# A change to a kernel

A Trainium2 kernel in raw Bass. Each change is traced through the code before it is run; then its result is given, and at the end why.

## The inputs

From the reference program:

~~~python
D_MODEL = 1024
BATCH = 1
SEQ = 512
DEPTH = 1
PLE_DIM = 256
M_HEADS = 4
M_HEAD_DIM = 128
M_WIDTH = M_HEADS * M_HEAD_DIM
M_CONV = 4
M_CHUNK = 64
DA_HEADS = 4
DA_HEAD_DIM = 64
DA_V_DIM = 2 * DA_HEAD_DIM
DA_QK_WIDTH = DA_HEADS * 2 * DA_HEAD_DIM
DA_WIDTH = DA_HEADS * DA_V_DIM
Q_BLOCK = 128
REL_BUCKETS = 32
REL_MAX_DIST = 128
D_FF = 2816
FFN_CONV = 3
N_BRANCHES = 2
EPS = 1e-6
NEG_BIG = -1e30
SPLITS = (M_WIDTH, M_WIDTH, M_WIDTH, M_WIDTH, M_HEADS, M_HEADS,
          DA_QK_WIDTH, DA_QK_WIDTH, DA_WIDTH, N_BRANCHES * D_MODEL)
IN_COLS = sum(SPLITS)
_first_inputs = first_inputs
DEPTH_2 = 2
N_MIXERS = 3
BLOCK = 128
NORM_EPS = 1e-6
SB_HEADS = 16
SB_HEAD_DIM = 64
SB_WIDTH = SB_HEADS * SB_HEAD_DIM
MLA_HEADS = 8
MLA_NOPE_DIM = 128
MLA_ROPE_DIM = 64
MLA_QK_DIM = MLA_NOPE_DIM + MLA_ROPE_DIM
MLA_V_DIM = 128
MLA_Q_RANK = 256
MLA_KV_RANK = 128
MLA_WIDTH = MLA_HEADS * MLA_V_DIM
ROPE_THETA = 10000.0
SWA_HEADS = 16
SWA_KV_HEADS = 4
SWA_HEAD_DIM = 64
H_A = 8
def setup_inputs(seed=0):
    out = dict(first_inputs(seed))
    for name, value in second_inputs(seed + 1).items():
        if name != "x":
            out[name + "_2"] = value
    for name, value in third_inputs(seed + 2).items():
        if name != "x":
            out[name + "_3"] = value
    return out
def setup_inputs(seed=0):
    import zlib
    import numpy as np
    out = dict(_drawn_inputs(seed))
    spreads = {}
    factors = {'m_conv_b': 7.518,
     'norm_ple_g': 8.0,
     'l0_norm_2': 8.0,
     'l1_norm_2': 8.0,
     'l1_q_a_norm_2': 8.0,
     'l1_kv_a_norm_2': 8.0,
     'l1_q_head_norm_2': 8.0,
     'l1_k_head_norm_2': 8.0,
     'norm_post_g_3': 23.424,
     'b_ada_3': 8.0,
     'norm_pre_g_3': 8.0,
     'sgu_ln_g_3': 6.527,
     'sgu_ln_b_3': 6.444,
     'sgu_b_3': 6.519,
     'fox_b_f_3': 3.939,
     'gnorm_a_g_3': 5.737,
     'gnorm_b_g_3': 5.94}
    for name, (base, spread) in spreads.items():
        noise = np.random.default_rng([zlib.crc32(name.encode()), seed]).standard_normal(out[name].shape)
        drawn = base * np.exp(spread * noise) if base else spread * noise
        out[name] = __import__('jax').numpy.asarray(drawn.astype(out[name].dtype))
    for name, factor in factors.items():
        out[name] = (out[name] * factor).astype(out[name].dtype)
    return out
~~~

## The kernel

This version passes the check below. Parts that the changes do not touch are left out, as marked.

~~~python
from contextlib import ExitStack
import numpy as np
import concourse.bass as bass
from concourse import mybir
F32 = mybir.dt.float32
F32R = mybir.dt.float32r
ALU = mybir.AluOpType
ACT = mybir.ActivationFunctionType
AX = mybir.AxisListType
P = 128
S = 512
D = 1024
DT = D // P
NQ = S // P
# ... lines 15 to 43 left out
def offsets(cols):
    at, out = 0, {}
    for name, n in cols.items():
        out[name] = at
        at += n
    return out, at
# ... lines 50 to 54 left out
G_PLE = G_FFN1 + 3 * CH
G_PGATE = G_PLE + 1
G_SBG = G_PGATE + 4
G_SBV, G_SBQK, G_OUT2 = G_SBG + 4, G_SBG + 8, G_SBG + 16
G_LAT = G_OUT2 + 4
# ... lines 60 to 66 stand in the diff
SHIFT_BANKS = ((2, 6), (4, 6, 7), (6, 7))
# ... lines 68 to 73 stand in the diff
NPANEL = G_FFN3 + 3 * CH
ARENA_N = 17472
def build(nc, x_in, p_in, par_in, con_in, hot_in, rows_in, sguw_in, w_in, ada_in, rel_tmp, out, stage):
    with ExitStack() as ctx:
        def sb(name, shape, dt=F32):
            return ctx.enter_context(nc.sbuf_tensor(name, shape, dt))
        sems = {}
        def sem(name):
            if name not in sems:
                sems[name] = ctx.enter_context(nc.semaphore(name))
            return sems[name]
        X = sb("X", [P, DT, S])
        HH = sb("HH", [P, DT, S], F32R)
        HL = sb("HL", [P, DT, S], F32R)
        YH = sb("YH", [P, DT, S], F32R)
        YL = sb("YL", [P, DT, S], F32R)
# ... lines 90 to 97 left out
        MOD = sb("MOD", [P, 72])
        COLS = sb("COLS", [P, 64])
        SHIFT = sb("SHIFT", [P, 48], F32R)
        ARENA = sb("ARENA", [P, ARENA_N])
        PS = ctx.enter_context(nc.psum_tensor("PS", [P, 8, S], F32))
# ... lines 103 to 111 left out
        LAT = 5
# ... lines 113 to 126 left out
        ACC2, FIRST, SQ, ACC1, NT, NRS = a(S), a(S), a.tiles(3), a(S), a.tiles(3), a(S)
# ... lines 128 to 149 left out
        GS, MIX, MT = a.tiles(4), a.tiles(8), a.tiles(2)
# ... lines 151 to 174 left out
        UG, VGT, FV = a.tiles(4), a.tiles(NQ, 512), a.tiles(NQ, 512)
# ... lines 176 to 183 left out
        def psb(b, rows=slice(0, P)):
            return PS[rows, b, :]
        @block.sync
        def _(sp):
            sp.dma_start(PAR[:, :], par_in).then_inc(sem("par_dma"), 16)
            sp.dma_start(WT[0][:, 0:PANEL // 2], w_in[0][:, 0:PANEL // 2]).then_inc(sem("w_dma0"), 16)
            for q in range(4):
                sp.dma_start(X[:, 2 * q:2 * q + 2, :], x_in[:, 2 * q:2 * q + 2, :]).then_inc(sem(f"x_dma{q}"), 16)
# ... lines 192 to 211 left out
            def store():
                for k in range(DT):
# ... lines 214 to 217 left out
                    sp.dma_start(out[:, k, :], X[:, k, :]).then_inc(sem("out_dma"), 16)
# ... lines 219 to 230 left out
        def _(pool):
# ... lines 232 to 244 left out
        def _(pe):
# ... lines 246 to 248 left out
            def open_panel(g):
                pe.wait_ge(sem("w_lo"), g + 1)
                return g
            def open_pieces(g):
                pe.wait_ge(sem("w_hi"), g + 1)
                opened.update(g=g, piece=0)
                return g
# ... lines 256 to 263 left out
            def take():
                t = tiles[0]
                tiles[0] += 1
                b = t % 2
                if t >= 2:
                    pe.wait_ge(sem(f"a_free{b}"), t // 2)
                return b
            def exact3(o, w, r, first, last, part=None):
                i0 = nc.tensor.matmul(o, w[0], r[0], start=first, stop=False, skip_group_check=True)
                if part and part[2]:
                    piece(part[0], part[1])
                nc.tensor.matmul(o, w[0], r[1], start=False, stop=False, skip_group_check=True)
                if part and not part[2]:
                    piece(part[0], part[1])
                i2 = nc.tensor.matmul(o, w[1], r[0], start=False, stop=last, skip_group_check=True)
                return i0, i2
            def wtile(s, kt, ncol, k, c0, c1, base=0):
                w = lambda t: t[s][:, base + k * ncol + c0:base + k * ncol + c1]
                return w(WH), w(WL)
            def used(g, i0):
                if not (isinstance(g, int) and g == 0):
                    i0.then_inc(sem("w_used"), 1)
            def feature_tiles(g, s, kt, ncol, rh, rl, cols, base=0, first_of_panel=True, bank=None, done="a_done"):
                for j, c in enumerate(cols):
                    b = take() if bank is None else bank(j)
                    for k in range(kt):
                        if kt == DT:
                            h_tile(k)
                        i0, i2 = exact3(psb(b), wtile(s, kt, ncol, k, c, c + P, base), (rh(k), rl(k)), k == 0, k == kt - 1,
# ... lines 293 to 295 left out
                    i2.then_inc(sem(done), 1)
            def token_tiles(g, s, kt, ncol, width, nt):
                per = S // width
                for t0 in range(0, NQ, per):
                    for c in range(0, ncol, width):
                        b = take()
                        for q in range(per):
                            tok = slice(P * (t0 + q), P * (t0 + q + 1))
                            for k in range(kt):
                                h_tile(k)
                                i0, i2 = exact3(PS[:, b, q * width:(q + 1) * width], (nt[0][:, k, tok], nt[1][:, k, tok]),
# ... lines 307 to 310 left out
                        i2.then_inc(sem("a_done"), 1)
            h_hi, h_lo = (lambda k: HH[:, k, :]), (lambda k: HL[:, k, :])
            y_hi, y_lo = (lambda k: YH[:, k, :]), (lambda k: YL[:, k, :])
            def square(k):
                pe.wait_ge(sem("sq_ready"), n["sq"] + k + 1)
                i = nc.tensor.matmul(psb(3), ONES, SQP[:, k, :], start=k == 0, stop=k == DT - 1, skip_group_check=True)
                if k == DT - 1:
                    i.then_inc(sem("ms_ready"), 1)
                    n["sq"] += DT
            def post_sum(bank, meanwhile):
                n["sq"] += DT
                n["acc"] += POST_ACC
                n["post"] = n.get("post", 0) + 1
                pe.wait_ge(sem("sq_acc"), n["acc"])
                for k in range(POST_ACC, DT):
                    if k > POST_ACC:
                        pe.wait_ge(sem("sq_ready"), n["sq"] - DT + k + 1)
                    part = SQ[:, (k - 1) % 3, :] if k > POST_ACC else ACC1
                    for t in range(NQ):
                        m = nc.tensor.matmul(PS[:, bank + t, 0:1], part[:, P * t:P * (t + 1)], ONES[:, 0:1], start=k == POST_ACC,
                                             stop=k == DT - 1, skip_group_check=True)
                m.then_inc(sem("ms_ready"), 1)
# ... lines 333 to 345 stand in the diff
                n["sq"] += DT
                n["acc"] += DT - 1
                if second:
                    pe.wait_ge(sem("sq_acc2"), DT - 1)
                    nc.tensor.matmul(psb(2), ONES, ACC2, start=True, stop=True)
# ... lines 351 to 355 left out
            def raw_tile(g, c, b, src=(HH, HL), ncol=256, opens=False, sums=None, last=False, shift=None, warm=0):
                s = g % 2
                if shift is not None:
                    shift_sums(g, c, *shift)
                keep_warm(psb(b), warm)
                for k in range(DT):
                    h_tile(k)
                    w = wtile(s, DT, ncol, k, c, c + P)
                    i0 = nc.tensor.matmul(psb(b), w[0], src[0][:, k, :], start=k == 0, stop=False, skip_group_check=True)
                    i1 = nc.tensor.matmul(psb(b), w[0], src[1][:, k, :], start=False, stop=False, skip_group_check=True)
                    piece(g, k * ncol + c + P)
                    i2 = nc.tensor.matmul(psb(b), w[1], src[0][:, k, :], start=False, stop=k == DT - 1, skip_group_check=True)
                    if opens and k == 0:
                        used(g, i0)
                    if last and k:
                        i1.then_inc(sem("raw_used"), 1)
                    if sums == "tiles":
                        if g == G_IF and k == 0:
                            pe.wait_ge(sem("ones_dma"), 16)
                        square(k)
                    if sums in ("one", "two") and k == 5:
                        norm_sum(sums == "two")
                i2.then_inc(sem("a_done"), 1)
# ... lines 379 to 382 left out
            def h_tile(k):
                if n["pending"]:
                    pe.wait_ge(sem("h_ready"), n["h"] + k + 1)
                    if k == DT - 1:
                        n["pending"] = False
                        n["h"] += DT
            def panel_h(g):
                open_pieces(g)
                feature_tiles(g, g % 2, 8, 256, h_hi, h_lo, (0, P))
            def v_panel(g):
                open_pieces(g)
                token_tiles(g, g % 2, 8, 256, 256, (HH, HL))
            def out_gemm(g0, src, ready):
                for g in range(g0, g0 + 4):
                    open_pieces(g)
                    for c in (0, P):
                        b = take()
                        for k in range(DT):
                            if g == g0 and c == 0:
                                pe.wait_ge(sem(ready), k + 1)
                            i0, i2 = exact3(psb(b), wtile(g % 2, 8, 256, k, c, c + P), (src[0][:, k, :], src[1][:, k, :]), k == 0, k == DT - 1,
# ... lines 404 to 406 left out
                        i2.then_inc(sem("a_done"), 1)
            def keep_warm(o, count):
                for _ in range(count):
                    nc.tensor.matmul(o, IDENT_R, CONR[:, 0:S], start=True, stop=True, skip_group_check=True)
            def out_step(g, src, ready, c, b, k):
                pe.wait_ge(sem(ready), k + 1)
                i0, i2 = exact3(psb(b), wtile(g % 2, 8, 256, k, c, c + P), (src[0][:, k, :], src[1][:, k, :]), k == 0, k == DT - 1)
                if c == 0 and k == 0:
                    used(g, i0)
                if k == DT - 1:
                    i2.then_inc(sem("a_done"), 1)
            def ahead_steps(g, c, b, k0, k1, frees=False):
                for k in range(k0, k1):
                    i0, i2 = exact3(psb(b), wtile(g % 2, 8, 256, k, c, c + P), (YH[:, k, :], YL[:, k, :]), k == 0, k == DT - 1,
# ... lines 421 to 423 left out
                if k1 == DT:
                    i2.then_inc(sem("ahead_done"), 1)
            fresh_h()
            open_panel(G_IF)
            raw_tile(G_IF, 0, take(), ncol=P, opens=True, sums="tiles")
# ... lines 429 to 472 left out
            def vd_tile(q, half):
# ... lines 474 to 477 left out
                for t in range(2):
                    tok = slice(P * (2 * half + t), P * (2 * half + t + 1))
                    for k in range(DT):
                        i0, i2 = exact3(PS[:, b, 256 * t:256 * t + 256], (HH[:, k, tok], HL[:, k, tok]), wtile(g % 2, 8, 256, k, 0, 256),
# ... lines 482 to 484 left out
                i2.then_inc(sem("a_done"), 1)
# ... lines 486 to 511 left out
            def da_panel(v):
# ... lines 513 to 516 left out
                for step in range(DA_STEPS[i], DA_STEPS[i + 1]):
# ... lines 518 to 522 left out
                    i0, i2 = exact3(psb(dq["b"]), wtile(g % 2, 8, 256, k, P * c, P * c + P), (h_hi(k), h_lo(k)), k == 0, k == DT - 1)
                    if step == 0:
                        used(g, i0)
                    if k == DT - 1:
                        i2.then_inc(sem("a_done"), 1)
            def da_score(v):
# ... lines 529 to 533 left out
                for c in range(2):
                    r = slice(64 * c, 64 * c + 64)
                    m = nc.tensor.matmul(PS[:, b + c, 0:w], QB_[r, h % 2, P * j:w], KB_[r, h % 2, 0:w], start=True, stop=False,
                                         skip_group_check=True)
                pe.wait_ge(sem("dbias_ready"), h + 1)
                o = 512 * (h % 2) + 384 - P * j
                for c in range(2):
                    for part in (LBH, LBL):
                        m = nc.tensor.matmul(PS[:, b + c, 0:w], FLIP_R, part[:, o:o + w], start=False, stop=part is LBL,
                                             skip_group_check=True)
# ... lines 544 to 554 left out
            def da_squares(h):
                b = take()
                pe.wait_ge(sem("dsq_ready"), h + 1)
                nc.tensor.matmul(psb(b), ONES, SQB_, start=True, stop=True).then_inc(sem("a_done"), 1)
            def merge_steps(mb, c, k0, k1):
# ... lines 560 to 563 left out
                for k in range(k0, k1):
                    i0, i2 = exact3(psb(mb[c]), wtile(G_MERGE % 2, 8, 256, k, c, c + P), (h_hi(k), h_lo(k)), k == 0, k == DT - 1,
# ... lines 566 to 568 left out
                if k1 == DT:
                    i2.then_inc(sem("a_done"), 1)
# ... lines 571 to 607 left out
            def ffn(g0, sums="one", shift=None, raws=2, src=(HH, HL)):
                t0 = tiles[0]
                def up(c, par_g):
                    raw = isinstance(c, int) and c == 0
                    for q in range(4):
# ... lines 613 to 621 left out
                            raw_tile(g, P * (q % 2), b, src, opens=q % 2 == 0 and (q > 0 or sums != "tiles"), sums=None if q else sums,
                                     last=src[0] is HH and q == raws - 1,
                                     shift=None if shift is None or (sums == "tiles" and not q) else (shift, SHIFT_BANKS[shift][q]),
                                     warm=WARM if sums == "tiles" and not q else 0)
# ... lines 626 to 628 left out
                        for k in range(8):
                            h_tile(k)
                            i0, i2 = exact3(psb(b), wtile(s, 8, 256, k, P * (q % 2), P * (q % 2) + P), (h_hi(k), h_lo(k)), k == 0, k == 7)
                            if q % 2 == 0 and k == 0:
                                used(g, i0)
                        i2.then_inc(sem("a_done"), 1)
                down0 = n.get("down", 0)
                b0 = (8 * CH + 4) * (down0 // CH)
                def down(c, s, last=False):
# ... lines 638 to 640 left out
                    for j in range(8):
                        b = 4 + j % 4
                        pe.wait_ge(sem("b_read"), b0 + 8 * c + j + 1)
                        for k in range(2):
                            i0, i2 = exact3(psb(b), wtile(s, 2, D, k, P * j, P * j + P), (YH[:, 4 * last + k, :], YL[:, 4 * last + k, :]), k == 0, k == 1)
                            if j == 0 and k == 0:
                                used(g, i0)
                        i2.then_inc(sem("b_done"), 1)
# ... lines 649 to 676 left out
            for p in range(SB_PAIRS):
                pe.wait_ge(sem("sqk_ready"), 2 * (p + 1))
                for i in (1, 3, 2, 0):
                    if p and i == 0:
                        pe.wait_ge(sem("so_read"), p)
                    for e in range(2):
                        b0, r = 2 + 3 * e, slice(64 * e, 64 * e + 64)
                        z = PSF[:, S * b0 + ZOFF[i]:S * b0 + ZOFF[i] + BLK[i]]
                        nc.tensor.matmul(z, SK_[r, p % 2, P * i:P * (i + 1)], SQ_[r, p % 2, P * i:S], start=i != 3, stop=False,
                                         skip_group_check=True)
# ... lines 687 to 715 left out
                if p < SB_PAIRS - 1:
                    for k in range(5, 8):
                        i0, i2 = exact3(psb(bk), wtile(g % 2, 8, 256, k, P, 2 * P), (h_hi(k), h_lo(k)), False, k == 7)
                    i2.then_inc(sem("a_done"), 1)
# ... lines 720 to 743 left out
            for k0, k1 in ((0, 2), (2, 3)):
# ... lines 745 to 747 left out
                m.then_inc(sem("a_done"), 1)
            for g in range(G_MLG + 1, G_MLG + 4):
                raw_panel(g)
            def mla_v(t0, t1):
                s = G_MLV % 2
                for t in range(t0, t1):
                    for c in range(2):
                        b = take()
                        i0, i2 = exact3(psb(b), (YH[:, LAT + 2, P * t:P * (t + 1)], YL[:, LAT + 2, P * t:P * (t + 1)]),
# ... lines 757 to 760 left out
                        i2.then_inc(sem("a_done"), 1)
# ... lines 762 to 771 left out
            def mla_sums(h):
# ... lines 773 to 778 left out
                m.then_inc(sem("a_done"), 1)
            def mla_spread(h):
                b = take()
                pe.wait_ge(sem("hdiag_ready"), h + 1)
                for t in range(NQ):
                    m = nc.tensor.matmul(PS[:, b, P * t:P * (t + 1)], ONES, RK[:, P * t:P * (t + 1)], start=True, stop=True,
                                         skip_group_check=True)
                m.then_inc(sem("a_done"), 1)
# ... lines 787 to 839 left out
                    mla_spread(h + 1)
            mla_values(n["att"] - 1)
            out_gemm(G_OUT3, (YH, YL), "mly_ready")
            ffn(G_FFN2, shift=0)
            def shift_ahead(g, m):
# ... lines 845 to 859 stand in the diff
            pe.wait_ge(sem("ln_ready"), NQ)
            pe.wait_ge(sem("sgw_ready"), 1)
            for q in range(4):
                b = take()
                for t in range(NQ):
                    for e in range(2):
                        hd = 2 * q + e
                        m = nc.tensor.matmul(PS[64 * e:64 * e + 64, b, P * t:P * (t + 1)], VGT[:, t, 64 * hd:64 * hd + 64], SGW[:, hd, :],
                                             start=True, stop=True, skip_group_check=True)
                m.then_inc(sem("a_done"), 1)
            fq = dict(b=0)
            def fox_panel(v):
# ... lines 872 to 874 left out
                g = G_FQK + p
                for step in range(FOX_STEPS[i], FOX_STEPS[i + 1]):
# ... lines 877 to 881 left out
                    i0, i2 = exact3(psb(fq["b"]), wtile(g % 2, 8, 256, k, P * c, P * c + P), (h_hi(k), h_lo(k)), k == 0, k == DT - 1)
                    if step == 0:
                        used(g, i0)
                    if k == DT - 1:
                        i2.then_inc(sem("a_done"), 1)
            def fox_score(v):
# ... lines 888 to 894 left out
                nc.tensor.matmul(o, LBH[:, S + w:S + w + 1].to_broadcast([P, P]), LBH[:, k], start=False, stop=False,
                                 skip_group_check=True)
                nc.tensor.matmul(o[:, q], IDENT_R, NEGM_R, start=False, stop=True, skip_group_check=True).then_inc(sem("s_ready"), 1)
# ... lines 898 to 917 left out
            for v in range(FOX_TILES):
# ... lines 919 to 922 left out
                if v == 6:
                    gate_sums(0, range(4), take()).then_inc(sem("a_done"), 1)
# ... lines 925 to 954 left out
            ffn(G_FFN3, sums="tiles", shift=2)
# ... lines 956 to 966 left out
        def _(act):
            n = dict(nt=0, ms=0, acc=0, ru=0, rr=0, att=0, x=0)
            tiles = [0]
            def f(o, i, fn, **kw):
                return nc.scalar.activation(o, i, fn, **kw)
# ... lines 972 to 976 left out
            def next_panel(g):
                if g + 1 < n_panels:
                    high(g + 1, (g + 1) % 2)
            def take():
                t = tiles[0]
                tiles[0] += 1
                act.wait_ge(sem("a_done"), t + 1)
                return t % 2
            def skip(k):
                tiles[0] += k
            def free(i, b):
                i.then_inc(sem(f"a_free{b}"), 1)
# ... lines 989 to 993 left out
            def square(src, k):
                if k >= 4:
                    act.wait_ge(sem("sq_acc"), n["acc"] + k - 3)
                f(SQ[:, (k - 1) % 3, :] if k else ACC1, src[:, k, :], ACT.Square).then_inc(sem("sq_ready"), 1)
# ... lines 998 to 1002 left out
            def squares(src, k0=0, k1=DT):
                for k in range(k0, k1):
                    fresh(k)
                    square(src, k)
            def raw(gain, k0=0, k1=DT, dst=HH):
                for k in range(k0, k1):
                    fresh(k)
                    f(dst[:, k, :], X[:, k, :], ACT.Copy, scale=gain(k)).then_inc(sem("hh_ready"), 1)
                    square(X, k)
# ... lines 1012 to 1021 stand in the diff
                f(COLS[:, 31:32], par("eps"), ACT.Sqrt)
            def root():
                act.wait_ge(sem("ms_ready"), n["ms"])
                f(NRS, psb(3), ACT.Sqrt, scale=1.0 / D, bias=par("eps")).then_inc(sem("root_ready"), 1)
            def take_raw():
                n["rr"] += 1
# ... lines 1028 to 1035 stand in the diff
                            act.wait_ge(sem("raw_used"), n["ru"] + k + 1)
                        else:
                            act.wait_ge(sem("a_done"), last + 1)
                    if shift is None:
                        i = nc.scalar.copy(HH[:, k, :], NT[:, k % 3, :])
                    else:
                        i = f(HH[:, k, :], NT[:, k % 3, :], ACT.Identity, bias=shift(k))
                    i.then_inc(sem("hh_ready"), 1)
                    if k == 5 and meanwhile:
                        meanwhile()
                n["nt"] += DT
                if last is not None:
                    n["ru"] += DT - 1
            def out_gemm(g0, gain, ahead=False):
# ... lines 1050 to 1059 left out
            def v_panel(g, dst, c0):
                next_panel(g)
                for q in range(2):
                    b = take()
                    free(nc.scalar.copy(dst[:, 2 * q:2 * q + 2, c0:c0 + 256], PS[:, b, :].rearrange("p (t n) -> p t n", t=2)), b)
            def gate_panel(g, dst, fn):
                next_panel(g)
                for q in range(2):
                    b = take()
                    free(f(dst[q], psb(b), fn), b)
# ... lines 1070 to 1072 left out
            for k in range(DT):
# ... lines 1074 to 1076 left out
                f(HH[:, k, :], X[:, k, :], ACT.Copy, scale=par("norm_mix", k)).then_inc(sem("hh_ready"), 1)
                f(SQP[:, k, :], X[:, k, :], ACT.Square).then_inc(sem("sq_ready"), 1)
# ... lines 1079 to 1093 left out
            f(LROW[4][0:4, :], LROW[4][0:4, :], ACT.Ln, bias=1.0).then_inc(sem("lf_ready"), 1)
# ... lines 1095 to 1156 left out
            def qk_copy(g, Q, K, w, name, scale=1.0):
                next_panel(g)
                for dst, sc in ((Q, scale), (K, 1.0)):
                    b = take()
                    f(dst[:, w % 2, :], psb(b), ACT.Copy, scale=sc).then_inc(sem(f"a_free{b}"), 1)
# ... lines 1162 to 1255 left out
            def ffn(g0, conv, shift=None, opened=False):
# ... lines 1257 to 1259 left out
                def mid(c):
                    for q in range(2):
                        if conv:
                            act.wait_ge(sem("cv_ready"), v0 + 2 * c + q + 1)
                            f(GE[:, q, :], CV[:, 2 + q, :], ACT.Gelu_apprx_tanh).then_inc(sem("ge_ready"), 1)
                        else:
                            act.wait_ge(sem("a_done"), t0 + 4 * c + q + 1)
# ... lines 1267 to 1327 left out
            def raw_final(k):
                fresh(k)
                f(YH[:, k, :], X[:, k, :], ACT.Copy, scale=COLS[:, 32 + k:33 + k]).then_inc(sem("hh_ready"), 1)
# ... lines 1331 to 1333 left out
                f(SQ2[:, (k - 1) % 2, :] if k else ACC2, X[:, k, :], ACT.Square, scale=par("norm_final", k)).then_inc(sem("sq_ready2"), 1)
# ... lines 1335 to 1349 left out
            f(NRS, NRS, ACT.Sqrt, scale=1.0 / D, bias=par("eps2")).then_inc(sem("root_ready"), 1)
            f(FIRST, psb(3), ACT.Sqrt, scale=1.0 / D, bias=par("eps")).then_inc(sem("first_ready"), 1)
# ... lines 1352 to 1365 left out
            for p in range(SB_PAIRS):
# ... lines 1367 to 1373 left out
                for e in range(2):
                    f(AZ[e], AZ[e], ACT.Ln, bias=1.0).then_inc(sem("sln_ready"), 1)
# ... lines 1376 to 1440 left out
            def mla_exp(v):
# ... lines 1442 to 1446 left out
                f(PB[:, v % 2, 0:P * (j + 1)], PS[:, 2 + v % 2, 0:P * (j + 1)], ACT.Exp, scale=COLS[:, c:c + 1],
                  bias=COLS[:, 16 + j:17 + j], accum_out=COLS[:, j:j + 1]).then_inc(sem("pe_exp"), 1)
# ... lines 1449 to 1459 left out
            for v in range(n["att"]):
# ... lines 1461 to 1464 left out
                if j == 1 and h + 1 < MLA_HEADS:
                    skip(1)
# ... lines 1467 to 1472 left out
                act.wait_ge(sem("ptr_ready"), v + 1)
                nc.scalar.copy(PT[:, v % 2, 0:P * (j + 1)], PS[:, 4 + v % 2, 0:P * (j + 1)]).then_inc(sem("pt_ready"), 1)
                if j == 0 and h + 1 < MLA_HEADS:
                    mla_root(h + 1)
            out_gemm(G_OUT3, lambda k: MOD[:, 8 + k:9 + k])
# ... lines 1478 to 1494 stand in the diff
            act.wait_ge(sem("fz_ready"), 1)
            f(NCUM[0:8, :], NCUM[0:8, :], ACT.Exp, scale=-1.0)
            act.drain()
            f(NCUM[0:8, :], NCUM[0:8, :], ACT.Ln, bias=1.0).then_inc(sem("fl_ready"), 1)
            for q in range(2):
                if q:
                    next_panel(G_VG + 1)
                for e in range(2):
                    b = take()
# ... lines 1504 to 1511 stand in the diff
                v_panel(G_FV + q, FV, 256 * q)
            qk_copy(G_FQK, FQ, FK, 0, "fqk_ready")
            skip(4)
            def fox_panel(v):
                p, i = (v + 1) // 8 + 1, (v + 1) % 8
                if p >= FOX_HEADS // 2:
                    return
                if i == 0:
                    next_panel(G_FQK + p)
# ... lines 1521 to 1525 left out
            def fox_exp(v):
# ... lines 1527 to 1529 left out
                f(PB_[:, v % 2, 0:P * (j + 1)], PS[:, 2 + v % 2, 0:P * (j + 1)], ACT.Exp, scale=FOX_D ** -0.5,
                  bias=COLS[:, 16 + j:17 + j], accum_out=COLS[:, j:j + 1]).then_inc(sem("pe_exp"), 1)
# ... lines 1532 to 1565 left out
            for k in range(4):
                act.wait_ge(sem("gn_ready"), k + 1)
                nc.scalar.copy(YH[:, 4 + k, :], YB[:, k, :]).then_inc(sem("gh_ready"), 1)
# ... lines 1569 to 1583 left out
            for k in range(LAST):
                act.wait_ge(sem("last_added"), k + 1)
                nc.scalar.copy(X[:, k, :], psb(LAST_BANKS[k])).then_inc(sem("x_added"), 1)
        @block.vector
        def _(dve):
# ... lines 1589 to 1591 left out
            def take():
                t = tiles[0]
                tiles[0] += 1
                dve.wait_ge(sem("a_done"), t + 1)
                return t % 2
            def skip(k):
                tiles[0] += k
            def free(i, b):
                i.then_inc(sem(f"a_free{b}"), 1)
# ... lines 1601 to 1605 left out
            def scale(name=True):
                b = take()
                i = tt(psb(b), psb(b), NRS, ALU.mult)
                if name:
                    i.then_inc(sem("raw_ready"), 1)
                return b
            def raw_lo(k, gain, dst=(HH, HL)):
                dve.wait_ge(sem("hh_ready"), n["hh"] + k + 1)
                stt(out=dst[1][:, k, :], in0=X[:, k, :], scalar=gain(k), in1=dst[0][:, k, :].bitcast(F32),
                    op0=ALU.mult, op1=ALU.subtract).then_inc(sem("h_ready"), 1)
            def accumulate(k):
                dve.wait_ge(sem("sq_ready"), n["sq"] + k + 1)
                if k:
                    tt(ACC1, ACC1, SQ[:, (k - 1) % 3, :], ALU.add).then_inc(sem("sq_acc"), 1)
            def normalise(gain, shift=None, meanwhile=None):
                for k in range(DT + 2):
                    if k < DT:
                        if k >= 3:
                            dve.drain()
                        stt(out=NT[:, k % 3, :], in0=X[:, k, :], scalar=gain(k), in1=NRS, op0=ALU.mult, op1=ALU.mult)\
                            .then_inc(sem("nt_ready"), 1)
                    if k >= 2:
                        j = k - 2
                        dve.wait_ge(sem("hh_ready"), n["hh"] + j + 1)
                        hh = HH[:, j, :].bitcast(F32)
                        if shift is None:
                            i = tt(HL[:, j, :], NT[:, j % 3, :], hh, ALU.subtract)
                        else:
                            i = stt(out=HL[:, j, :], in0=NT[:, j % 3, :], scalar=shift(j), in1=hh, op0=ALU.add, op1=ALU.subtract)
                        i.then_inc(sem("h_ready"), 1)
                        if j == 3 and meanwhile:
                            meanwhile()
                n["hh"] += DT
            def new():
                dve.drain().then_inc(sem("x_new"), 1)
            def split(src, k, done=None):
# ... lines 1642 to 1644 left out
                if done:
                    i.then_inc(sem(done), 1)
# ... lines 1647 to 1727 left out
            def m_arg(h):
                dve.wait_ge(sem("mb_ready"), h + 1)
                for i in range(NQ):
                    ts(ARG[h % 2][:, OFF[i]:OFF[i] + BLK[i]], PS[:, 2, P * i:S], COLS[:, 32 + 4 * i + h:33 + 4 * i + h], 0.0,
                       ALU.add, ALU.min).then_inc(sem("arg_ready"), 1)
# ... lines 1733 to 1829 left out
            def da_scale(v):
# ... lines 1831 to 1841 left out
                stt(out=AJ[:, j % 2, 0:w], in0=SS[:, p + 1, 0:w], scalar=r1, in1=AJ[:, j % 2, 0:w],
                    op0=ALU.mult, op1=ALU.add).then_inc(sem("aj_ready"), 1)
# ... lines 1844 to 1880 left out
            def mix_split(k):
                nc.vector.tensor_copy(HH[:, k, :], MIX[:, k, :])
                dve.drain()
                tt(HL[:, k, :], MIX[:, k, :], HH[:, k, :].bitcast(F32), ALU.subtract).then_inc(sem("mix_ready"), 1)
# ... lines 1885 to 1918 left out
            def ffn(gain, shift, conv_on, dst, m=0):
# ... lines 1920 to 1926 left out
                def raw_gate(q):
                    dve.wait_ge(sem("a_done"), t0 + q + 1)
# ... lines 1929 to 1931 left out
                    tt(psb(b), psb(b), NRS, ALU.mult).then_inc(sem("raw_ready"), 1)
                def up(c, q0=0, q1=4):
                    if conv_on:
                        for q in range(q0, q1):
                            b = (t0 + q) % 2
                            dve.wait_ge(sem("a_done"), t0 + 4 * c + q + 1)
# ... lines 1938 to 1945 left out
                    else:
                        dve.drain()
                        for q in range(2):
                            dve.wait_ge(sem("a_done"), t0 + 4 * c + 2 + q + 1)
# ... lines 1950 to 1969 left out
                def down(c, last=False, early=False):
                    after = (lambda k: par("norm_ple", k)) if conv_on else None
                    for j in range(8):
                        dve.wait_ge(sem("b_done"), 8 * (down0 + c) + j + 1)
                        tt(dst[:, j, :], psb(4 + j % 4), dst[:, j, :], ALU.add).then_inc(sem("b_read"), 1)
# ... lines 1975 to 2024 left out
            def accumulate2(k):
                dve.wait_ge(sem("sq_ready2"), k + 1)
                if k:
                    tt(ACC2, ACC2, SQ2[:, (k - 1) % 2, :], ALU.add).then_inc(sem("sq_acc2"), 1)
# ... lines 2029 to 2032 left out
            for k in range(8):
# ... lines 2034 to 2037 left out
                tt(X[:, k, :], X[:, k, :], PSG[:, k % 2, :], ALU.add).then_inc(sem("pg_used"), 1)
# ... lines 2039 to 2080 left out
            i.then_inc(sem("shift_ready"), 1)
# ... lines 2082 to 2145 left out
            def mla_squares(h):
                tt(SQR[0:64, 0:3:2, :], SQR[0:64, 0:3:2, :], SQR[0:64, 1:4:2, :], ALU.add).then_inc(sem("hc_ready"), 1)
# ... lines 2148 to 2176 left out
            def mla_out(h, ahead):
# ... lines 2178 to 2184 left out
                if h >= 0:
                    dve.drain()
                    tt(YL[:, h, :], LG[:, h, :], YH[:, h, :].bitcast(F32), ALU.subtract).then_inc(sem("mly_ready"), 1)
# ... lines 2188 to 2199 left out
            for v in range(NQ * MLA_HEADS):
# ... lines 2201 to 2208 left out
                if j == 2 and h + 2 < MLA_HEADS:
                    skip(2)
# ... lines 2211 to 2217 left out
            add_out(lambda k: MOD[:, 8 + k:9 + k])
            def mod(s, kind):
                return lambda k: MOD[:, 24 * s + 8 * kind + k:24 * s + 8 * kind + k + 1]
            def post_factor():
                n["root"] += 1
                n["post"] = n.get("post", 0) + 1
                dve.wait_ge(sem("root_ready"), n["root"])
                nc.vector.reciprocal(COLS[:, 44:48], COLS[:, 40:44])
                dve.drain()
# ... lines 2227 to 2239 stand in the diff
                        dve.drain().then_inc(sem("x_new"), 1)
                n["hh"] += DT
                n["sq"] += DT
            def last_post(s):
                post_factor()
                for k in range(DT):
                    i = stt(out=ACC[:, k, :], in0=ACC[:, k, :], scalar=mod(s, 2)(k), in1=psb(5), op0=ALU.mult, op1=ALU.mult)
                    if k < LAST:
                        i.then_inc(sem("last_norm"), 1)
                    else:
# ... lines 2250 to 2269 stand in the diff
            nc.vector.memset(YB[0:8, 0, :], 1.0)
            dve.wait_ge(sem("fl_ready"), 1)
            dve.drain()
            tt(z, z, NCUM[0:8, :], ALU.subtract)
            dve.drain()
            nc.vector.tensor_tensor_scan(NCUM[0:8, :], YB[0:8, 0, :], z, 0.0, ALU.mult, ALU.add)
# ... lines 2276 to 2280 left out
            tt(LBH[:, S:S + 8], CON[:, ident:ident + 8], CON[:, ident + 32:ident + 40], ALU.add)
# ... lines 2282 to 2301 left out
            for t in range(NQ):
                ts(VGT[:, t, :], VGT[:, t, :], STAT[:, 24 + 2 * t:25 + 2 * t], STAT[:, 44 + t:45 + t], ALU.subtract, ALU.mult)
            dve.drain()
            for t in range(NQ):
                tt(VGT[:, t, :], VGT[:, t, :], LNB[:, 0, :], ALU.mult)
# ... lines 2307 to 2313 stand in the diff
                free(tt(YA[:, q, :].rearrange("p (t i) -> p t i", t=NQ), PS[:, b, :].rearrange("p (t i) -> p t i", t=NQ), bias, ALU.add), b)
            dve.wait_ge(sem("ug_ready"), 1)
            dve.drain()
            for q in range(4):
                i = tt(YA[:, q, :], YA[:, q, :], UG[:, q, :], ALU.mult)
            dve.drain().then_inc(sem("ya_ready"), 1)
            def fox_softmax(v):
                j = v % NQ
                dve.wait_ge(sem("s_ready"), n["att"] + v + 1)
                nc.vector.tensor_reduce(COLS[:, 20 + j:21 + j], PS[:, 2 + v % 2, 0:P * (j + 1)], AX.X, ALU.max)
# ... lines 2324 to 2353 left out
            for k in range(5):
# ... lines 2355 to 2357 left out
                if k:
                    dve.wait_ge(sem("gh_ready"), k)
                    dve.drain()
                    tt(YL[:, 3 + k, :], YB[:, k - 1, :], YH[:, 3 + k, :].bitcast(F32), ALU.subtract).then_inc(sem("gy_ready"), 1)
# ... lines 2362 to 2377 left out
def pack(w, groups):
    kt = w.shape[0] // P
    out = np.zeros((len(groups), P, PANEL), np.float32)
    for n, cols in enumerate(groups):
        sub = np.zeros((kt, P, len(cols)), np.float32)
        keep = cols >= 0
        sub[:, :, keep] = w[:, cols[keep]].reshape(kt, P, -1)
        out[n, :, :kt * len(cols)] = sub.transpose(1, 0, 2).reshape(P, -1)
    return out
def cols(*spans):
    return np.concatenate([np.arange(a, b) if a >= 0 else np.full(b, -1) for a, b in spans])
def runs(start, width, count, step=None):
    return [cols((start + i * (step or width), start + i * (step or width) + width)) for i in range(count)]
# ... lines 2391 to 2395 left out
def weight_stream(a):
    out = []
    w = a["w_in"]
    q0, k0, v0, o0, i0, f0, dq, dk, dv, ga = np.cumsum([0, 512, 512, 512, 512, 4, 4, 512, 512, 512])
# ... lines 2400 to 2421 left out
    out += list(pack(w, [cols((0, 256)), cols((Q_RANK, c2), (c2, c3), (c2 + 32, c3), (c2, c2 + 32))]))
    out += list(pack(w, runs(c3, 256, 4)))
    ukv, uq = a["l1_w_ukv_2"], a["l1_w_uq_2"]
    vp = pack(ukv, [cols(*[(256 * h + P, 256 * h + 256) for h in range(MLA_HEADS)])])
    qp = pack(uq, [cols((MLA_QK * h, MLA_QK * h + MLA_QK), (MLA_QK * h + 160, MLA_QK * h + 192), (MLA_QK * h + 128, MLA_QK * h + 160))
                   for h in range(MLA_HEADS)])
    kp = pack(ukv, [cols((256 * h, 256 * h + P)) for h in range(MLA_HEADS)])
    for h in range(MLA_HEADS):
        out.append(np.concatenate([qp[h][:, :512], kp[h][:, :PANEL - 512]], 1))
        if h == 0:
            out += list(vp)
    out += list(pack(a["l1_w_out_2"], runs(0, 256, 4)))
    def swiglu(k):
        wg, wu = (pack(a[name][0, k], runs(0, 256, CH)) for name in ("ffn_w_gate_3", "ffn_w_up_3"))
        first = [x for c in range(CH) for x in (wg[c], wu[c])]
# ... lines 2437 to 2444 stand in the diff
    assert len(out) == NPANEL, (len(out), NPANEL)
    return np.stack(out)
def param_table(a):
    t = np.zeros((P, NPAR), np.float32)
    def put(name, v):
# ... lines 2450 to 2456 left out
    put("pre", a["norm_pre_g_3"]); put("post", a["norm_post_g_3"]); put("gn_a", a["gnorm_a_g_3"]); put("gn_b", a["gnorm_b_g_3"])
# ... lines 2458 to 2528 left out
~~~

## The check

Each version is built for the chip and then run in the instruction-level simulator with its race detector on. The run must end, and the outputs must be finite and agree with the reference within bounds. A version can fail by a data race, a semaphore race, a deadlock, NaN or inf, wrong values, a read of memory that it has not written, or a refusal by the build. The simulator fills memory that was never written with NaN and refuses most reads of bytes that still belong to an earlier tile. The race detector takes semaphore waits and drains, with what follows from them, as order. Queue order serves between TensorE's matmuls and transposes, except in the row-tile case below; on another engine it does not order a compute instruction's write after an earlier compute instruction's read, whatever the distance. It also counts as data races, when nothing orders them, two engines on one PSUM bank and 32-partition quadrant, reads included; two matmuls from different row tiles of one tiling mode into one bank and quadrant; and two Pool instructions in which different Q7 cores both read or both write the same 16 partitions, the cores being counted from each operand's start partition. A wait on an engine's compute instruction covers its earlier compute instructions. Most reads of SBUF or PSUM bytes last written under another tensor's name are refused, padding included.

## Change 1, to the kernel above

~~~diff
--- before.py
+++ after.py
@@ -60,7 +60,7 @@
 G_MLG, G_MLH, G_MLV, G_OUT3 = G_LAT + 2, G_LAT + 6, G_LAT + 7, G_LAT + 15
 G_FFN2 = G_OUT3 + 4
 G_FF = G_FFN2 + 3 * CH
-G_U, G_VG, G_FV, G_FQK, G_OUT4 = (G_FF + 1, G_FF + 4), G_FF + 2, G_FF + 5, G_FF + 7, G_FF + 11
+G_U, G_VG, G_FV, G_FQK, G_OUT4 = (G_FF + 1, G_FF + 2), G_FF + 3, G_FF + 5, G_FF + 7, G_FF + 11
 FOX_TILES = FOX_HEADS * NQ
 DA_TILES = DA_HEADS * NQ
 DA_STEPS = (0, 5, 10, 16, 16)
@@ -68,6 +68,7 @@
 POST_ACC = 4
 LAST, LAST_BANKS = 5, (4, 6, 0, 1, 7)
 WARM = 8
+U_BANKS, U_SHIFTS = (2, 5), ((6, 0), (7, 0), (7, 2), (7, 4))
 M_V = P + 1
 FOX_STEPS = (0, 3, 6, 8, 10, 12, 14, 16)
 G_FFN3 = G_OUT4 + 4
@@ -333,13 +334,12 @@
                 meanwhile()
                 pe.wait_ge(sem("diag_ready"), n["post"])
                 nc.tensor.matmul(psb(5), ONES, NRS, start=True, stop=True).then_inc(sem("nrow_ready"), 1)
-            def shift_sums(g, c, m, o, opens=False):
+            def shift_sums(g, c, m, o, opens=False, ncol=256, at=0):
                 pe.wait_ge(sem("shift_ready"), 1)
                 for k in range(DT):
-                    w, v = wtile(g % 2, DT, 256, k, c, c + P) if g != G_FF else wtile(g % 2, DT, P, k, c, c + P), \
-                        SHIFT[:, 16 * m + 2 * k:16 * m + 2 * k + 2]
-                    i0 = nc.tensor.matmul(PS[:, o, 0:2], w[0], v, start=k == 0, stop=False, skip_group_check=True)
-                    nc.tensor.matmul(PS[:, o, 0:2], w[1], v, start=False, stop=k == DT - 1, skip_group_check=True)
+                    w, v = wtile(g % 2, DT, ncol, k, c, c + P), SHIFT[:, 16 * m + 2 * k:16 * m + 2 * k + 2]
+                    i0 = nc.tensor.matmul(PS[:, o, at:at + 2], w[0], v, start=k == 0, stop=False, skip_group_check=True)
+                    nc.tensor.matmul(PS[:, o, at:at + 2], w[1], v, start=False, stop=k == DT - 1, skip_group_check=True)
                     if opens and k == 0:
                         used(g, i0)
             def norm_sum(second=False):
@@ -845,15 +845,49 @@
                 open_panel(g)
                 shift_sums(g, 0, m, SHIFT_BANKS[m][0], opens=True)
             post_sum(0, lambda: shift_ahead(G_FF, 1))
+            def shift_u(q, g, c, ncol=256):
+                shift_sums(g, c, 1, U_SHIFTS[q][0], ncol=ncol, at=U_SHIFTS[q][1])
+            def u_tile(g, c, b, ncol=256, opens=False, done="u_done"):
+                for k in range(DT):
+                    i0, i2 = exact3(psb(b), wtile(g % 2, DT, ncol, k, c, c + P), (y_hi(k), y_lo(k)), k == 0, k == DT - 1)
+                    if opens and k == 0:
+                        used(g, i0)
+                i2.then_inc(sem(done), 1)
+            def token_panel(g):
+                open_pieces(g)
+                b = take(), take()
+                for k in range(DT):
+                    h_tile(k)
+                    for t in range(NQ):
+                        tok = slice(P * t, P * t + P)
+                        i0, i2 = exact3(PS[:, b[t // 2], 256 * (t % 2):256 * (t % 2) + 256], (HH[:, k, tok], HL[:, k, tok]),
+                                        wtile(g % 2, DT, 256, k, 0, 256), k == 0 and t % 2 == 0, k == DT - 1, (g, 256 * k + 256, True))
+                        if k == 0 and t == 0:
+                            used(g, i0)
+                        if k == DT - 1 and t % 2:
+                            i2.then_inc(sem("a_done"), 1)
+            shift_u(0, G_FF, P)
             fresh_h()
-            raw_tile(G_FF, 0, take(), ncol=P, sums="tiles", warm=WARM)
+            fb = take(), take()
+            keep_warm(psb(fb[0]), WARM // 2)
+            for k in range(DT):
+                h_tile(k)
+                for e in range(2):
+                    _, i2 = exact3(psb(fb[e]), wtile(G_FF % 2, DT, 256, k, P * e, P * e + P), (y_hi(k), y_lo(k)), k == 0, k == DT - 1)
+                    if k == DT - 1:
+                        i2.then_inc(sem("a_done"), 1)
+                square(k)
             g = open_panel(G_U[0])
-            raw_tile(g, 0, take(), opens=True, shift=(1, SHIFT_BANKS[1][1]))
-            raw_tile(g, P, take(), last=True, shift=(1, SHIFT_BANKS[1][2]))
+            shift_u(1, g, 0)
+            u_tile(g, 0, U_BANKS[0], opens=True)
+            shift_u(2, g, P)
+            u_tile(g, P, U_BANKS[1])
+            g = open_panel(G_U[1])
+            shift_u(3, g, 0, P)
+            u_tile(g, 0, take(), P, opens=True, done="a_done")
             fresh_h()
-            for g in (G_VG, G_VG + 1):
-                v_panel(g)
-            panel_h(G_U[1])
+            token_panel(G_VG)
+            v_panel(G_VG + 1)
             for g in (G_FV, G_FV + 1):
                 v_panel(g)
             panel_h(G_FQK)
@@ -1012,10 +1046,10 @@
             def post_root(bank):
                 act.wait_ge(sem("ms_ready"), n["ms"])
                 f(COLS[:, 40:44], PS[:, bank:bank + NQ, 0], ACT.Sqrt, scale=1.0 / D, bias=par("eps")).then_inc(sem("root_ready"), 1)
-            def raw_after_post(gain):
+            def raw_after_post(gain, dst=HH):
                 for k in range(DT):
                     fresh(k)
-                    f(HH[:, k, :], X[:, k, :], ACT.Copy, scale=gain(k)).then_inc(sem("hh_ready"), 1)
+                    f(dst[:, k, :], X[:, k, :], ACT.Copy, scale=gain(k)).then_inc(sem("hh_ready"), 1)
                     f(SQP[:, k, :], X[:, k, :], ACT.Square).then_inc(sem("sq_ready"), 1)
                 settle(acc=0)
             def sqrt_ahead():
@@ -1028,8 +1062,10 @@
                 tiles[0] += 1
                 act.wait_ge(sem("raw_ready"), n["rr"])
                 return (tiles[0] - 1) % 2
-            def normalise(shift=None, last=None, meanwhile=None):
+            def normalise(shift=None, last=None, meanwhile=None, early=None):
                 for k in range(DT):
+                    if k == 3 and early:
+                        early()
                     act.wait_ge(sem("nt_ready"), n["nt"] + k + 1)
                     if last is not None:
                         if k < DT - 1:
@@ -1478,17 +1514,22 @@
             ffn(G_FFN2, False, lambda k: MOD[:, k:k + 1])
             post_root(0)
             next_panel(G_FF)
-            raw_after_post(lambda k: MOD[:, 32 + k:33 + k])
+            raw_after_post(lambda k: MOD[:, 32 + k:33 + k], YH)
             root()
             skip(1)
             next_panel(G_U[0])
+            def u_gate(q, b):
+                return f(UG[:, q, :], psb(b), ACT.Gelu_apprx_tanh, bias=COLS[:, 24 + q:25 + q])
             b = take_raw()
-            free(f(UG[:, 0, :], psb(b), ACT.Gelu_apprx_tanh, bias=COLS[:, 28:29]), b)
-            def u_last():
-                b = take_raw()
-                free(f(UG[:, 1, :], psb(b), ACT.Gelu_apprx_tanh, bias=COLS[:, 29:30]), b)
-                next_panel(G_VG)
-            normalise(lambda k: MOD[:, 24 + k:25 + k], last=tiles[0], meanwhile=u_last)
+            free(u_gate(0, b), b)
+            normalise(lambda k: MOD[:, 24 + k:25 + k], early=lambda: next_panel(G_U[1]))
+            for q in (1, 2):
+                act.wait_ge(sem("u_raw"), q)
+                u_gate(q, U_BANKS[q - 1])
+            b = take_raw()
+            free(u_gate(3, b), b)
+            act.drain().then_inc(sem("ug_ready"), 1)
+            next_panel(G_VG)
             act.dma_start(LNB, rows_in[:, 0:1024].rearrange("p (k n) -> p k n", k=2)).then_inc(sem("rows_dma"), 16)
             act.dma_start(SGB, rows_in[:, 1024:1536].rearrange("p (q i) -> p q i", q=4)).then_inc(sem("rows_dma"), 16)
             act.dma_start(SGW, sguw_in).then_inc(sem("rows_dma"), 16)
@@ -1504,8 +1545,6 @@
                     free(f(VGT[:, 2 * e:2 * e + 2, 256 * q:256 * q + 256], PS[:, b, :].rearrange("p (t n) -> p t n", t=2),
                            ACT.Gelu_apprx_tanh), b)
             act.drain().then_inc(sem("vg_ready"), 1)
-            gate_panel(G_U[1], [UG[:, 2, :], UG[:, 3, :]], ACT.Gelu_apprx_tanh)
-            act.drain().then_inc(sem("ug_ready"), 1)
             act.wait_ge(sem("lv_ready"), 1)
             f(STAT[:, 40:44], STAT[:, 40:44], ACT.Sqrt, bias=par("eps")).then_inc(sem("lr_ready"), 1)
             for q in range(2):
@@ -2227,13 +2266,13 @@
                 tt(NRS.rearrange("p (t n) -> p t n", t=NQ), IDENT.unsqueeze(1).to_broadcast([P, NQ, P]),
                    COLS[:, 44:48].unsqueeze(2).to_broadcast([P, NQ, P]), ALU.mult).then_inc(sem("diag_ready"), 1)
                 dve.wait_ge(sem("nrow_ready"), n["post"])
-            def post(s, gain):
+            def post(s, gain, dst=(HH, HL)):
                 post_factor()
                 for k in range(DT + 2):
                     if k < DT:
                         stt(out=NT[:, k % 3, :], in0=ACC[:, k, :], scalar=mod(s, 2)(k), in1=psb(5), op0=ALU.mult, op1=ALU.mult)
                     if k >= 2:
-                        raw_lo(k - 2, gain)
+                        raw_lo(k - 2, gain, dst)
                     if k < DT:
                         dve.drain()
                         tt(X[:, k, :], X[:, k, :], NT[:, k % 3, :], ALU.add)
@@ -2250,20 +2289,25 @@
                         dve.drain()
                         tt(X[:, k, :], X[:, k, :], ACC[:, k, :], ALU.add).then_inc(sem("x_final"), 1)
             ffn(mod(0, 1), mod(0, 0), False, ACC)
-            post(0, mod(1, 1))
+            post(0, mod(1, 1), (YH, YL))
             root()
             b = scale(False)
             nc.vector.tensor_reduce(COLS[:, 30:31], PS[:, SHIFT_BANKS[1][0], 0:2], AX.X, ALU.add)
             dve.drain()
             z = YB[0:8, 1, :]
             free(ts(z, PS[0:8, b, :], COLS[0:8, 30:31], par("fox_bf", 0, slice(0, 8)), ALU.add, ALU.add), b)
-            def raw_u(q):
-                b = take()
-                nc.vector.tensor_reduce(COLS[:, 28 + q:29 + q], PS[:, SHIFT_BANKS[1][q + 1], 0:2], AX.X, ALU.add)
-                dve.drain()
-                tt(psb(b), psb(b), NRS, ALU.mult).then_inc(sem("raw_ready"), 1)
-            raw_u(0)
-            normalise(mod(1, 1), mod(1, 0), meanwhile=lambda: raw_u(1))
+            def raw_u(q, b, done="raw_ready"):
+                o, at = U_SHIFTS[q]
+                nc.vector.tensor_reduce(COLS[:, 24 + q:25 + q], PS[:, o, at:at + 2], AX.X, ALU.add)
+                dve.drain()
+                tt(psb(b), psb(b), NRS, ALU.mult).then_inc(sem(done), 1)
+            raw_u(0, take())
+            normalise(mod(1, 1), mod(1, 0))
+            b = take()
+            for q in (1, 2):
+                dve.wait_ge(sem("u_done"), q)
+                raw_u(q, U_BANKS[q - 1], "u_raw")
+            raw_u(3, b)
             dve.drain()
             log_sigmoid_begin(z, NCUM[0:8, :], "fz_ready")
             ts(z, z, 0.0, None, ALU.min)
@@ -2307,7 +2351,7 @@
             dve.drain()
             for t in range(NQ):
                 tt(VGT[:, t, :], VGT[:, t, :], LNB[:, 1, :], ALU.add).then_inc(sem("ln_ready"), 1)
-            skip(2 + 4 + 2)
+            skip(4 + 2)
             for q in range(4):
                 b = take()
                 bias = SGB[:, q, :].unsqueeze(1).to_broadcast([P, NQ, P])
@@ -2437,8 +2481,9 @@
         return ffn_panels(first, rows2(a["ffn_w_down_3"][0, k]), CH)
     out += swiglu(0)
     w = a["w_in_3"]
-    out += list(pack(w, [cols((2560, 2568), (-1, 120))]))
-    out += list(pack(w, runs(0, 256, 1) + runs(512, 256, 2) + runs(256, 256, 1) + runs(2048, 256, 2)))
+    out += list(pack(w, [cols((2560, 2568), (-1, 120), (0, P)), cols((P, 3 * P))]))
+    out += list(pack(w, [cols((3 * P, 4 * P))]))
+    out += list(pack(w, runs(512, 256, 2) + runs(2048, 256, 2)))
     out += list(pack(w, [cols((1024 + P * p, 1024 + P * p + P), (1536 + P * p, 1536 + P * p + P)) for p in range(4)]))
     out += list(pack(a["w_out_3"], runs(0, 256, 4)))
     out += swiglu(1)
~~~

### Trace

1. The diff, in order.
- Constants: `G_U = (G_FF+1, G_FF+2)`, `G_VG = G_FF+3`; new `U_BANKS = (2, 5)` and `U_SHIFTS` on banks 6 and 7.
- `shift_sums`: gains `ncol` and a column offset `at`.
- PE section: F and the first u tile run together from YH/YL; three more u tiles follow (banks 2, 5 and a rotating one); `token_panel` serves the first VG panel; semaphore `u_done`.
- ACT: `raw_after_post` into YH; `normalise` gains `early`; u gates read banks 2 and 5 after `u_raw`; `ug_ready` moves earlier; `gate_panel` call removed.
- DVE: `post` into (YH, YL); `raw_u` writes COLS 24..27; `skip(2 + 4 + 2)` becomes `skip(4 + 2)`.
- Host packing: panel order and widths.

2. Do the panels agree with the indices? The G_FF panel is 8 + 120 + 128 = 256 columns, so F is at c=0 and u 0..127 at c=P. The next holds u 128..383 and the next u 384..511 with 128 columns, which matches `ncol=P` in `shift_u(3, g, 0, P)` and `u_tile(..., P, ...)`. Then come two VG panels (+3, +4) and two FV (+5, +6). The total is 7 before FQK, as before. Whether the omitted loader treats G_FF as narrow is not printed.

3. Weight splits. `next_panel(g)` splits g+1. The ACT calls are G_FF (splits +1), G_U[0] (+2), early G_U[1] (+3), G_VG (+4), then in the loop G_VG+1 (+5 = G_FV). Each panel is split once, in order. `used` fires once per panel: G_FF in `shift_ahead`, both U panels in `u_tile(opens=True)`, VG in `token_panel`.

4. Tile rotation, with t for the first F tile. PE takes t, t+1 (`fb`), t+2 (last u), t+3, t+4 (`token_panel`), then two in `v_panel`. ACT skips 1, `take_raw` returns (t+1)%2, then (t+2)%2, then four takes for VG. DVE takes t in `scale(False)`, t+1 in `raw_u(0, take())`, t+2 in `b = take()`. Two fewer tiles after VG matches the removed `panel_h(G_U[1])`, the removed `gate_panel` and the 2 dropped from `skip`. Counts agree.

5. Can waits form a cycle? `early` at k=3 makes ACT wait for the split of VG, which presumably needs PE inside U1. PE's `take()` for t+2 needs tile t freed, which the DVE `ts(z, ...)` does before `normalise`. U1's split was asked for at `next_panel(G_U[0])`, before. PE's u tiles read YH/YL and need no normalised h. DVE at k=3 waits for `hh_ready` of j=1, which ACT has already given for k=0..2; at k=5 it blocks until ACT resumes, but PE needs nothing from it. `token_panel` needs t+1 freed (`u_gate(0)`) and t+2 freed (`u_gate(3)`). `u_gate(3)` needs DVE past `normalise` and a_done of t+2, both before `token_panel` in PE order. No cycle.

6. Bank 5. DVE reads `psb(5)` in `post` for k=0..7, and PE writes bank 5 in the third u tile. Could they meet? PE passes `h_tile(7)` in the `fb` loop first, that is `h_ready` at n+8, raised by `raw_lo(7)` at trip k=9, behind the last `psb(5)` read on DVE. A wait on that instruction covers the earlier ones. Closed.

7. Banks 2, 3 and 0/1. `post_root` on ACT reads banks 0..3; DVE waits for `root_ready`, raises `diag_ready`, and PE waits for that before `nrow`. Everything in this block follows. ACT's `root` reads bank 3 while PE may write bank 2: different banks.

8. Banks 6 and 7. `shift_u(0)` writes bank 6 after `diag_ready`, hence after DVE's `down` reads. `raw_u(0)` reads it after a_done of t+1, later in PE order, and PE does not return to bank 6 here. Bank 7 receives columns 0:2, 2:4 and 4:6. Could DVE read bank 7 for q=1 while PE writes for q=3? `b = take()` stands before the q loop and waits for the last u tile, behind all bank 7 writes. Each new `start` clears bits over the bank but leaves data, as the Trainium skill's PSUM page states, and each group is complete by then.

9. The u tiles on banks 2 and 5. DVE multiplies in place and raises `u_raw`; ACT waits for q=1 and 2. While ACT reads bank 2, DVE is on banks 7 and 5. The COLS reduce is drained before the `tt` that increments, so the bias is present. After `u_gate(2)`, PE cannot reach fox scores in bank 2 before `ln_ready`, which follows the gates. Omitted users of COLS 24..27 cannot be checked.

10. YH/YL. ACT writes YH after `fresh(k)`, which follows DVE's `nrow_ready` wait, and PE's last YH reads in ffn `down` precede `nrow`. DVE `raw_lo` takes `dst[0]` = YH after `hh_ready` and writes YL. PE reads both behind `h_tile(k)`, later ones after all eight. Both tensors are F32R.

11. Removing `last=tiles[0]` from ACT `normalise` drops the `raw_used` waits on HH. Does anything still read HH? The raw tiles now read YH; the ffn2 HH readers precede `nrow` on PE. With `last=True` gone, PE does not increment `raw_used`, and ACT does not add to `n["ru"]`. Consistent for ffn3.

12. `token_panel` numbers: t=0 starts bank b[0] columns 0:256 with the bank cleared; t=1 goes to 256:512 without start, bits clear, so it overwrites; t=2 starts b[1]. At k=7, t=1 and t=3 raise a_done, in take order. ACT's `VGT[:, 2e:2e+2]` view matches two tokens by 256. The `piece` wait stands before r[1] = WL is read. Layout and order fit.

13. UG[2] and UG[3] are written earlier than before. The arena neighbours are omitted; UG[0] and UG[1] already go there at this time, and ACC's reads end in `post`, ordered before by `hh`/`nt` waits. SQP is read by PE squares before `ms_ready`. No printed line shows a live overlap.

14. Values: u is (gain·x)W times NRS plus the shift sum; q maps to UG[q] and COLS 24+q, and F still uses COLS 30 from bank 4. `post(1)` and later calls keep the default (HH, HL).

15. Forecast: no fault is found on the printed lines. The riskiest new access is PE's write of bank 5 against DVE's `psb(5)` reads, closed by `h_tile(7)`; next is bank 7, closed by the early `b = take()`. The residue is the omitted loader, arena and COLS lines. A pass is expected.

Verdict before the run: it passes the check (chance of passing: 80 in 100).

### Result

The version passed the check. It also gave the right result on a Trainium2 chip.

## Why change 1 passed

A near version failed with a data race:

~~~text
PsumBankConflict: PSUM bank conflict (core 0): PE WRITE(PS) and the earlier DVE READ(PS) both use PSUM bank 6, partitions 0-31, and nothing orders them: the earlier instruction is DVE instruction #1438 and engine PE is only synchronized with DVE instructions through #1433.
Prior Instruction I-14615 : DVE TensorReduce wait:S[a_done]>=286 out=[dt.float32@COLS_set+24:[[64, 128], [1, 1]]] in=[dt.float32@PS_set+3072:[[4096, 128], [1, 2]]] op=AluOpType.add axis=AxisListType.X 
[cut]
~~~

From that version to this one:

~~~diff
--- before.py
+++ after.py
@@ -69,5 +69,5 @@
 LAST, LAST_BANKS = 5, (4, 6, 0, 1, 7)
 WARM = 8
-U_BANKS, U_SHIFTS = (2, 5), ((6, 0), (7, 0), (7, 2), (6, 2))
+U_BANKS, U_SHIFTS = (2, 5), ((6, 0), (7, 0), (7, 2), (7, 4))
 M_V = P + 1
 FOX_STEPS = (0, 3, 6, 8, 10, 12, 14, 16)
@@ -2304,8 +2304,9 @@
             raw_u(0, take())
             normalise(mod(1, 1), mod(1, 0))
+            b = take()
             for q in (1, 2):
                 dve.wait_ge(sem("u_done"), q)
                 raw_u(q, U_BANKS[q - 1], "u_raw")
-            raw_u(3, take())
+            raw_u(3, b)
             dve.drain()
             log_sigmoid_begin(z, NCUM[0:8, :], "fz_ready")
~~~

The weak place is the pair of banks holding the shift sums, which PE writes and DVE reads on separate queues. In the near version `U_SHIFTS` put q=3 at `(6, 2)`. The message names DVE's TensorReduce into `COLS_set+24`, reading two elements at `PS_set+3072`, which is 6·512: `raw_u(0)` on bank 6, columns 0:2. PE's unordered write there is `shift_u(3)`. PE was synchronized there only through #1433, not #1438. Disjoint columns do not help: the rule in the message and on the Trainium skill's PSUM page is bank × quadrant.

Here q=3 is `(7, 4)`, so PE does not come back to bank 6 in this block. That leaves three PE groups on bank 7. DVE's `b = take()` before the q loop waits for `a_done` of the last u tile, which PE issues after all bank 7 sums, so both bank 7 reads for q=1 and 2, and the one for q=3, come later. With `take()` left in `raw_u(3, take())`, `u_done` at 1 would by itself order only the q=1 sums; that half alone was not run.

The trace in hindsight. Step 8 decided it: it placed q=0 alone on bank 6, "PE does not return to bank 6 here", and closed bank 7 by `b = take()` standing before the q loop. Those are the two places where the near version differs. The rechecked counts (panels +1 to +5, tiles t to t+4, `raw_lo(7)` at trip 9) hold. Steps 2 and 13, and the COLS part of step 9, rested on left-out lines, as step 10 did for `fresh`; step 5 had a "presumably" on the panel split. The pass settles for this check, and the chip run for the values, that the loader, arena and COLS users fit.

To carry over. When small partial sums for several tiles share PSUM banks, check for each bank that every read by the other engine waits for the last write to that bank, or that the next write waits for the read; separate columns of one bank are no protection.
